# A change to a kernel

A Trainium2 kernel in Tile for eight cores. Each change is traced through the code before it is run; then its result is given, and at the end why.

## The inputs

From the reference program:

~~~python
D_MODEL = 1024
BATCH = 1
SEQ = 256
DEPTH = 1
CHUNK = 64
Q_BLOCK = 128
POOL_WINDOWS = (2, 4, 8, 16)
N_POOL_GROUPS = len(POOL_WINDOWS)
POOL_WIDTH = D_MODEL // 2
POOL_GROUP = POOL_WIDTH // N_POOL_GROUPS
N_HEADS = 4
HEAD_DIM = D_MODEL // 16
V_HEAD_DIM = 2 * HEAD_DIM
QK_WIDTH = N_HEADS * 2 * HEAD_DIM
ATTN_WIDTH = N_HEADS * V_HEAD_DIM
ROT_DIM = HEAD_DIM // 4
ROPE_THETA = 500000.0
N_BRANCHES = 2
IN_WIDTH = POOL_WIDTH + 2 * QK_WIDTH + ATTN_WIDTH + N_BRANCHES * D_MODEL
N_EXPERTS = 32
TOP_K = 4
D_EXPERT = D_MODEL
SWIGLU_LIMIT = 7.0
SWIGLU_ALPHA = 1.702
NORM_EPS = 1e-6
kernel_name = "hybrid_pool_diffattn_moe_block"
_drawn_inputs = setup_float32
def setup_float32(seed: int = 0) -> dict:
    key = jax.random.key(0)
    ks = jax.random.split(key, 26)
    f32 = jnp.float32
    nrm = lambda k, shape, sc: jax.random.normal(k, shape, f32) * sc
    L, D, E, F = DEPTH, D_MODEL, N_EXPERTS, D_EXPERT
    return {
        "x": nrm(ks[0], (BATCH, SEQ, D), 1.0),
        "mix_norm_g": 1.0 + nrm(ks[1], (L, D), 0.05),
        "w_in": nrm(ks[2], (L, D, IN_WIDTH), D ** -0.5),
        "b_branch_gate": nrm(ks[3], (L, N_BRANCHES * D), 0.02),
        "pool_w": nrm(ks[4], (L, N_POOL_GROUPS, POOL_GROUP, POOL_GROUP), POOL_GROUP ** -0.5),
        "pool_scale": 1.0 + nrm(ks[5], (L, POOL_WIDTH), 0.1),
        "pool_up": nrm(ks[6], (L, POOL_WIDTH, D), POOL_WIDTH ** -0.5),
        "q_norm_g": 1.0 + nrm(ks[7], (L, HEAD_DIM), 0.05),
        "k_norm_g": 1.0 + nrm(ks[8], (L, HEAD_DIM), 0.05),
        "lambda_q1": nrm(ks[9], (L, HEAD_DIM), 0.1),
        "lambda_k1": nrm(ks[10], (L, HEAD_DIM), 0.1),
        "lambda_q2": nrm(ks[11], (L, HEAD_DIM), 0.1),
        "lambda_k2": nrm(ks[12], (L, HEAD_DIM), 0.1),
        "subln_g": 1.0 + nrm(ks[13], (L, V_HEAD_DIM), 0.05),
        "attn_up": nrm(ks[14], (L, ATTN_WIDTH, D), ATTN_WIDTH ** -0.5),
        "w_out": nrm(ks[15], (L, D, D), D ** -0.5),
        "ffn_norm_g": 1.0 + nrm(ks[16], (L, D), 0.05),
        "router_w": nrm(ks[17], (L, D, E), D ** -0.5),
        "router_b": nrm(ks[18], (L, E), 0.01),
        "exp_w_gate": nrm(ks[19], (L, E, D, F), D ** -0.5),
        "exp_b_gate": nrm(ks[20], (L, E, F), 0.02),
        "exp_w_up": nrm(ks[21], (L, E, D, F), D ** -0.5),
        "exp_b_up": nrm(ks[22], (L, E, F), 0.02),
        "exp_w_down": nrm(ks[23], (L, E, F, D), F ** -0.5),
        "exp_b_down": nrm(ks[24], (L, E, D), 0.02),
    }
def setup_float32(seed=0):
    import zlib
    import numpy as np
    out = dict(_drawn_inputs(seed))
    spreads = {}
    factors = {'b_branch_gate': 3.16,
     'lambda_k1': 5.419,
     'exp_b_gate': 7.054,
     'exp_b_up': 8.0,
     'exp_b_down': 6.691}
    for name, (base, spread) in spreads.items():
        noise = np.random.default_rng([zlib.crc32(name.encode()), seed]).standard_normal(out[name].shape)
        drawn = base * np.exp(spread * noise) if base else spread * noise
        out[name] = __import__('jax').numpy.asarray(drawn.astype(out[name].dtype))
    for name, factor in factors.items():
        out[name] = (out[name] * factor).astype(out[name].dtype)
    return out
def setup_inputs():
    return {k: jnp.asarray(v).astype(jnp.bfloat16) for k, v in setup_float32(0).items()}
~~~

## The kernel

This version passes the check below. Parts that the changes do not touch are left out, as marked.

~~~python
import numpy as np
import ml_dtypes
import concourse.bass as bass
from concourse import mybir
BF = mybir.dt.bfloat16
F32 = mybir.dt.float32
ALU = mybir.AluOpType
ACTF = mybir.ActivationFunctionType
AX = mybir.AxisListType
ALL8 = ("core_a", "core_b", "hbm")
NE = 4
CAP = 64
THR = 64
EPS = 1e-6
DEPTH = 1 << 20
EARLY = 1 << 20
BLOCKS = ((0, 512), (512, 768), (768, 1024))
def input_shard_spec():
    return {
        "w_out": (None, ALL8[:2], None),
        "pool_up": (None, None, ALL8[:2]),
        "attn_up": (None, None, ALL8[:2]),
        "exp_w_gate": (None, ALL8, None, None),
        "exp_b_gate": (None, ALL8, None),
        "exp_w_up": (None, ALL8, None, None),
        "exp_b_up": (None, ALL8, None),
        "exp_w_down": (None, ALL8, None, None),
        "exp_b_down": (None, ALL8, None),
    }
def _tables():
    bf = ml_dtypes.bfloat16
    core = np.zeros((8, 128, 352), np.float32)
    tok = np.arange(256)
    for c in range(8):
        half = c % 2
        own = half * 128 + np.arange(128)
        w = (2, 4, 8, 16)[c // 2]
        d = own[None, :] - tok[:, None]
        a = ((d >= 0) & (d < w)) / np.minimum(own[None, :] + 1, w) - (d == 0)
        core[c, :, 0:256] = a.reshape(2, 128, 128).transpose(1, 0, 2).reshape(128, 256)
        core[c, :, 256 + half] = 1.0
        for j in range(8):
            core[c, j, 258 + j] = 1.0
        for k in range(2):
            core[c, 8 + 8 * half + 2 * (c // 2) + k, 266 + k] = 0.5
        core[c, 24 + c // 2, 268] = 1.0
        core[c, :, 269] = c % 4 in (1, 2)
        core[c, :, 270] = c % 4 in (0, 3)
        core[c, :, 271 + c // 4] = 1.0
        core[c, {1: 0, 2: 1}.get(c % 4, 2), 275] = 1.0
        core[c, 2 * half:2 * half + 2, 274] = 1.0
        for h in range(2):
            for i in range(16):
                core[c, 16 * c + i, 288 + 32 * h + 16 * h + i] = 1.0
    com = np.zeros((128, 192), np.float32)
    p = np.arange(128)
    com[:, 0:128] = np.eye(128)
    for h in range(2):
        com[:, 128 + 32 * h + 16 * h: 128 + 32 * h + 16 * h + 16] = (p[:, None] % 16 == np.arange(16)[None, :])
    rot = 16
    inv = 500000.0 ** (-np.arange(0, rot, 2, dtype=np.float32) / np.float32(rot))
    ang = np.arange(256, dtype=np.float32)[:, None] * inv[None, :].astype(np.float32)
    cs = np.concatenate([np.cos(ang), np.sin(ang)], 1).astype(np.float32)
    f = np.zeros((128, 48), np.float32)
    f[:, 0:32] = cs.reshape(2, 128, 16).transpose(1, 0, 2).reshape(128, 32)
    f[:, 32:48] = -f[:, [8, 9, 10, 11, 12, 13, 14, 15, 24, 25, 26, 27, 28, 29, 30, 31]]
    com = np.concatenate([com.astype(bf).view(np.float32), f], 1)
    msk = np.zeros((4, 512), np.float32)
    for j in range(4):
        msk[j, 0:128] = (np.arange(128) // 64 == j % 2)
        msk[j, 128:384] = np.where(tok // 64 > j, -30000.0, 0.0)
    for j in range(4):
        msk[j, 384 + 32 * j:416 + 32 * j] = 1.0
    return core.astype(bf), com, msk.astype(bf)
def kernel(tc, ins, outs):
    nc = tc.nc
    out = outs[0]
    core_np, com_np, m_np = _tables()
    t_core = nc.inline_tensor(core_np, name="t_core")
    t_com = nc.inline_tensor(com_np, name="t_com")
    t_m = nc.inline_tensor(m_np, name="t_m")
    pid = nc.sync.partition_id()
    gp = [list(range(8))]
    from contextlib import ExitStack
    with ExitStack() as st:
        cp = st.enter_context(tc.sbuf_pool(name="const", bufs=1))
        rp = st.enter_context(tc.sbuf_pool(name="recv", bufs=1))
        wp = st.enter_context(tc.sbuf_pool(name="wts", bufs=1))
        pp = st.enter_context(tc.psum_pool(name="ps", bufs=1))
        def bank(i, shape, dt=F32, name="pb"):
            return pp.tile(shape, dt, name=f"{name}", tag=f"bank{i}")
        every = rp.tile([128, 8, 128], BF, name="every")
        big = rp.tile([128, 2048], BF, name="big")
        rs1 = rp.tile([128, 2, 1024], BF, name="rs1")
        H2 = rp.tile([128, 4, 2, 256], BF, name="H2")
        comb4 = rp.tile([128, 2, 4], F32, name="comb4")
        blocks = BLOCKS
        rs2 = [big[:, 0:1024].rearrange("p (h c) -> p h c", h=2)]
        outg = [big[:, 1024:2048].rearrange("p (g c) -> p g c", c=256)]
        rcv = big[:].rearrange("p (r h d) -> p r h d", r=8, h=2)
        rs2 += [rp.tile([128, 2, hi - lo], BF, name=f"rs2_{lo}")[:] for lo, hi in blocks[1:]]
        outg += [rp.tile([128, (hi - lo) // 128, 256], BF, name=f"outg_{lo}")[:] for lo, hi in blocks[1:]]
        cc = st.enter_context(tc.collective(
            replica_groups=gp, sems=5 + 2 * len(BLOCKS),
            shared_outs=[every[:], big[:], rs1[:], H2[:], comb4[:], *rs2[1:], *outg[1:]]))
        S_Q, S_O, S_R1, S_H, S_C = cc.sems[:5]
        sems2 = [(cc.sems[5 + 2 * b], cc.sems[6 + 2 * b]) for b in range(len(blocks))]
        ones = cp.tile([128, 128], BF, name="ones")
        nc.vector.memset(ones[:], 1.0)
        half_c = cp.tile([128, 8], F32, name="half_c")
        nc.vector.memset(half_c[:], -0.5)
        epsc = cp.tile([128, 1], F32, name="epsc")
        nc.vector.memset(epsc[:], EPS)
        tl = cp.tile([128, 1], F32, name="tl")
        nc.scalar.activation(tl[:], epsc[:], ACTF.Sqrt)
        xt = cp.tile([128, 2, 1024], BF, name="xt", tag="A4", bufs=1)
        xr = ins["x"][0].rearrange("(h p) d -> p h d", p=128)
        nc.sync.dma_start(out=xt[:, 0, :], in_=xr[:, 0, :])
        comf = cp.tile([128, 144], F32, name="comf")
        nc.scalar.dma_start(out=comf[:], in_=t_com[:, :])
        com = comf[:].bitcast(BF)
        nc.scalar.dma_start(out=xt[:, 1, :], in_=xr[:, 1, :])
        rows = cp.tile([28, 128], BF, name="rows")
        nc.scalar.dma_start(out=rows[0:8, :], in_=ins["mix_norm_g"][0].rearrange("(a p) -> a p", p=128))
        nc.scalar.dma_start(out=rows[8:24, :], in_=ins["b_branch_gate"][0].rearrange("(a p) -> a p", p=128))
        nc.scalar.dma_start(out=rows[24:28, :], in_=ins["pool_scale"][0].rearrange("(a p) -> a p", p=128))
        rw = cp.tile([128, 4, 2, 32], BF, name="rw")
        nc.scalar.dma_start(out=rw[:].rearrange("p c j e -> p c (j e)"),
                          in_=ins["router_w"][0].rearrange("(c i j) e -> i c (j e)", c=4, j=2))
        rowg = cp.tile([3, 64], BF, name="rowg")
        rowb = cp.tile([8, 128], BF, name="rowb")
        nc.vector.memset(rowb[:], 0.0)
        ident = com[:, 0:128]
        onesf = cp.tile([128, 128], F32, name="onesf")
        nc.vector.memset(onesf[:], 1.0)
        ebias = cp.tile([128, 2, NE, 128], BF, name="ebias")
        bd = cp.tile([128, 1024], BF, name="bd")
        nc.vector.memset(ebias[:], 0.0)
        nc.vector.memset(bd[:], 0.0)
        w_in = ins["w_in"][0].rearrange("(a p) f -> p a f", p=128)
        wx = cp.tile([128, 8, 256], BF, name="wx", tag="q4", bufs=3)
        nc.sync.dma_start(out=wx[:], in_=w_in[:, :, bass.ds((pid % 4) * 512 + (pid // 4) * 256, 256)])
        core = cp.tile([128, 352], BF, name="core")
        nc.sync.dma_start(out=core[:], in_=t_core[bass.ds(pid, 1), :, :].rearrange("o p f -> p (o f)"))
        wg = cp.tile([128, 8, 256], BF, name="wg", tag="q4", bufs=3)
        nc.sync.dma_start(out=wg[:], in_=w_in[:, :, bass.ds((pid % 2) * 1024 + (pid // 2) * 256 + 2048, 256)])
        cf = comf[:, 96:144]
        msk = cp.tile([4, 512], BF, name="msk")
        nc.gpsimd.dma_start(out=msk[:], in_=t_m[:, :])
        nc.gpsimd.dma_start(out=rowg[0:1, :], in_=ins["q_norm_g"][:, :])
        nc.gpsimd.dma_start(out=rowg[1:2, :], in_=ins["k_norm_g"][:, :])
        nc.gpsimd.dma_start(out=rowg[2:3, :], in_=t_m[0:1, 0:64])
        nc.gpsimd.dma_start(out=rowb[0:1, :], in_=ins["subln_g"][:, :])
        for i, n in enumerate(("lambda_q1", "lambda_k1", "lambda_q2", "lambda_k2")):
            last_row = nc.gpsimd.dma_start(out=rowb[1 + i:2 + i, 0:64], in_=ins[n][:, :])
        pw = cp.tile([128, 128], BF, name="pw")
        nc.sync.dma_start(out=pw[:], in_=ins["pool_w"][0, bass.ds(pid // 2, 1)].rearrange("o c d -> c (o d)"))
        up = cp.tile([128, 4, 256], BF, name="up")
        pid_p = nc.gpsimd.partition_id()
        with tc.If(pid_p % 2 == 0) as branch:
            nc.gpsimd.dma_start(out=up[:], in_=ins["pool_up"][0].rearrange("(g p) c -> p g c", p=128))
        with branch.Else():
            nc.gpsimd.dma_start(out=up[:], in_=ins["attn_up"][0].rearrange("(g p) c -> p g c", p=128))
        wo = cp.tile([128, 2, 1024], BF, name="wo", tag="q4", bufs=3)
        nc.sync.dma_start(out=wo[:], in_=ins["w_out"][0].rearrange("(k p) d -> p k d", p=128))
        hG = [wp.tile([128, 1, 1024], BF, name=f"hG{i}", tag=f"hG{i}", bufs=1) for i in range(2)]
        hG = [t[:, 0, 512 * j:512 * j + 512].rearrange("p (k t) -> p k t", k=2) for t in hG for j in range(2)]
        wtiles = {}
        wlast = {}
        dmas = []
        def load(key, shape, src):
            t = wp.tile(shape, BF, name="w_%s_%d_%d_%d" % key, tag="w", bufs=54)
            d = nc.sync.dma_start(out=t[:], in_=src)
            dmas.append((d.ins, shape[1] * shape[2] * 256))
            total = 0
            for prev, size in reversed(dmas):
                total += size
                if total > (DEPTH if len(dmas) > 40 else EARLY):
                    tc.add_manual_dep(d.ins, prev.name, mybir.DependencyInfo(
                        mybir.DependencyClass.Sync, mybir.DependencyReason.DATA), reason="weight queue depth")
                    break
            wtiles[key] = t
        for e in range(NE):
            for k in ("exp_w_gate", "exp_w_up"):
                src = ins[k][0, e].rearrange("(a p) f -> p a f", p=128)
                for q in range(8):
                    load((k, e, q, 0), [128, 1, 1024], src[:, q:q + 1, :])
            src = ins["exp_w_down"][0, e].rearrange("(a p) f -> p a f", p=128)
            if e < NE - 1:
                for q in range(8):
                    load(("d", e, q, 0), [128, 1, 1024], src[:, q:q + 1, :])
            else:
                for b, (lo, hi) in enumerate(blocks):
                    cuts = range(0, 9, 1024 // (hi - lo))
                    for f0, f1 in zip(cuts, cuts[1:]):
                        key = ("d", e, f0, 1000 + lo)
                        load(key, [128, f1 - f0, hi - lo], src[:, f0:f1, lo:hi])
                        for f in range(f0, f1):
                            wlast[lo, f] = wtiles[key][:, f - f0, :]
        def wdown(e, f, lo):
            if e < NE - 1:
                return wtiles["d", e, f, 0][:, 0, :], 0
            return wlast[lo, f], lo
        def after(d, e):
            tc.add_manual_dep(d.ins, e.ins.name, mybir.DependencyInfo(
                mybir.DependencyClass.NoSync, mybir.DependencyReason.DATA), reason="order")
            return d
        def after_h(d):
            return after(d, hd)
        def warm(n, d, b=7):
            pd = bank(b, [128, 256], name="pd")
            for _ in range(n):
                last = nc.tensor.matmul(pd[:], ones[:], core[:, 0:256], start=True, stop=True)
                if d is not None:
                    after(last, d)
            return last
# ... lines 217 to 219 left out
        junk = cp.tile([128, 1024], BF, name="junk")
        ss1 = cp.tile([128, 2], F32, name="ss1")
        r1 = cp.tile([128, 2], F32, name="r1")
        def rsqrt_of(dst, ss, n, scale):
            nc.vector.tensor_scalar(dst, ss, scale, EPS, ALU.mult, ALU.add)
            return nc.gpsimd.tensor_tensor(dst, dst, half_c[0:dst.shape[0], 0:n], ALU.pow)
        colsT = cp.tile([128, 11], F32, name="colsT")
        gm1 = cp.tile([128, 8], F32, name="gm1")
# ... lines 228 to 230 left out
        half_f = cp.tile([128, 8], F32, name="half_f")
        nc.vector.tensor_copy(half_f[:, 0:2], core[:, 256:258])
        nc.vector.tensor_copy(half_f[:, 2:8], core[:, 269:275])
        hT = [cp.tile([128, 2, 256], BF, name=f"hT{i}", tag=f"hx{i}", bufs=1) for i in range(4)]
# ... lines 235 to 240 left out
        s3 = cp.tile([3, 128], BF, name="s3")
# ... lines 242 to 247 left out
        cm = cp.tile([128, 2, 24], F32, name="cm")
# ... lines 249 to 253 left out
        G = cp.tile([128, 2, 4, 64], F32, name="G", tag="t2", bufs=5)
        SN = cp.tile([128, 2, 4, 16], F32, name="SN")
# ... lines 256 to 268 left out
        r1q = cp.tile([128, 2], F32, name="r1q")
        nc.vector.tensor_tensor(r1q[:], r1[:], r1[:], ALU.mult)
        nc.vector.tensor_scalar(r1q[:], r1q[:], 1.0 / 64, None, ALU.mult)
        diag = cp.tile([128, 2, 128], F32, name="diag", tag="diag", bufs=1)
        for h in range(2):
            nc.vector.tensor_scalar(diag[:, h, :], ident, r1[:, h:h + 1], None, ALU.mult)
        r1x = cp.tile([128, 2, 2], F32, name="r1x")
# ... lines 276 to 284 left out
        isel = cp.tile([128, 2, 128], BF, name="isel")
        for h in range(2):
            nc.vector.tensor_scalar(isel[:, h, :], ident, half_f[:, h:h + 1], None, ALU.mult)
        uind = cp.tile([4, 128], BF, name="uind")
        after_h(nc.vector.tensor_scalar(uind[:], msk[:, 0:128], half_f[0:4, 7:8], None, ALU.mult))
        qT = cp.tile([128, 2, 128], BF, name="qT")
        nc.vector.memset(qT[:], 0.0)
        sq = cp.tile([128, 8, 64], F32, name="sq", tag="t2", bufs=5)
        qk4 = prj[:].rearrange("p h (j d) -> p (h j) d", d=64)
        nc.scalar.activation(sq[:], qk4, ACTF.Square)
        ssq = cp.tile([128, 8], F32, name="ssq")
        qn = cp.tile([128, 8, 64], F32, name="qn", tag="t2", bufs=5)
        qr = cp.tile([128, 8, 64], BF, name="qr", tag="qr", bufs=1)
        rt = cp.tile([128, 8, 16], F32, name="rt")
# ... lines 299 to 313 left out
        snd = cp.tile([128, 2, 2, 2, 2, 128], BF, name="snd", tag="B4", bufs=1)
# ... lines 315 to 324 left out
        colsB = cp.tile([128, 8], F32, name="colsB")
# ... lines 326 to 328 left out
        lp = cp.tile([64, 2], F32, name="lp")
# ... lines 330 to 332 left out
        s0 = cp.tile([8, 128], BF, name="s0")
# ... lines 334 to 336 left out
        gsub = cp.tile([128, 128], F32, name="gsub")
        after(nc.scalar.mul(gsub[:], pgs[:], 0.8), sc)
        cnt_i = cp.tile([128, 192], mybir.dt.int32, name="cnt_i", tag="ex0", bufs=1)
        after(nc.gpsimd.iota(cnt_i[:, 0:128], pattern=[[1, 128]], base=0, channel_multiplier=-1), last_row)
        nc.gpsimd.iota(cnt_i[:, 128:192], pattern=[[1, 64]], base=1, channel_multiplier=0)
        Lst = cp.tile([128, 128], BF, name="Lst")
        after(nc.vector.tensor_scalar(Lst[:], cnt_i[:, 0:128], 0.0, None, ALU.is_gt), sv)
        count = cp.tile([128, 64], F32, name="count")
        after(nc.vector.tensor_copy(count[:], cnt_i[:, 128:192]), sv)
        iota = count[:]
        if THR < CAP:
            first = cp.tile([128, 64], F32, name="first")
            nc.vector.tensor_copy(first[:], count[:])
            nc.vector.memset(first[:, THR:], -1.0)
            iota = first[:]
        le = cp.tile([128, 2], F32, name="le")
        after(nc.scalar.activation(le[:], pls[:], ACTF.Exp), sc)
        lam = cp.tile([128, 1], F32, name="lam")
# ... lines 355 to 357 left out
        rB = cp.tile([128, 256], F32, name="rB", tag="rB", bufs=1)
# ... lines 359 to 368 left out
        kT = cp.tile([128, 256], BF, name="kT")
# ... lines 370 to 381 left out
        pT = cp.tile([128, 128], BF, name="pT")
# ... lines 383 to 385 left out
        mine = cp.tile([128, 4, 2, 128], BF, name="mine")
        nc.scalar.activation(mine[:, :, 0, :], pyg[:].unsqueeze(1).to_broadcast([128, 4, 128]), ACTF.Copy, scale=colsT[:, 10:11])
        mx = cp.tile([128, 2], F32, name="mx")
        nc.vector.reduce_max(mx[:], psc[:], AX.X)
        nmx = cp.tile([128, 2], F32, name="nmx")
        nc.vector.tensor_scalar(nmx[:], mx[:], -0.125, None, ALU.mult)
        ex = cp.tile([128, 2, 256], BF, name="ex", tag="t1", bufs=1)
        sm = cp.tile([128, 2], F32, name="sm")
        eT = cp.tile([128, 2, 256], BF, name="eT", tag="qr", bufs=1)
# ... lines 395 to 407 left out
        rs = cp.tile([128, 2], F32, name="rs")
        nc.vector.reciprocal(rs[:], sm[:])
        nc.vector.tensor_tensor(rs[:, 1:2], rs[:, 1:2], lam[:], ALU.mult)
        o1 = cp.tile([128, 128], F32, name="o1")
        nc.vector.tensor_scalar(o1[:], po[:, 0, :], rs[:, 0:1], None, ALU.mult)
        nc.vector.scalar_tensor_tensor(o1[:], po[:, 1, :], rs[:, 1:2], o1[:], ALU.mult, ALU.add)
        so = cp.tile([128, 1], F32, name="so")
        nc.scalar.activation(junk[:, 0:128], o1[:], ACTF.Square, accum_out=so[:])
        rsqrt_of(so[:], so[:], 1, 1.0 / 128)
        ob = cp.tile([128, 128], BF, name="ob")
# ... lines 418 to 425 left out
        rb = cp.tile([1, 32], BF, name="rb")
        after(nc.gpsimd.dma_start(out=rb[:], in_=ins["router_b"][:, :]), pow1)
        g2r = cp.tile([4, 256], BF, name="g2r")
        after(nc.gpsimd.dma_start(out=g2r[:], in_=ins["ffn_norm_g"][0].rearrange("(c f) -> c f", c=4)), pow1)
        after(nc.gpsimd.dma_start(out=ebias[0:8, 0], in_=ins["exp_b_gate"][0].rearrange("e (a p) -> a e p", p=128)), pow1)
        after(nc.gpsimd.dma_start(out=ebias[0:8, 1], in_=ins["exp_b_up"][0].rearrange("e (a p) -> a e p", p=128)), pow1)
        after(nc.gpsimd.dma_start(out=bd[0:NE, :], in_=ins["exp_b_down"][0]), pow1)
        blk = cp.tile([128, 8, 64], BF, name="blk")
# ... lines 434 to 440 left out
        th = cp.tile([128, 2, 256], F32, name="th", tag="t2", bufs=5)
# ... lines 442 to 446 left out
        mT = cp.tile([128, 2, 256], BF, name="mT")
# ... lines 448 to 453 left out
        part = cp.tile([128, 2, 1024], BF, name="part", tag="B4", bufs=1)
# ... lines 455 to 468 left out
        for first in (True, False):
# ... lines 470 to 475 left out
            if first:
                pg2 = bank(1, [128, 256], name="pg2")
                nc.tensor.matmul(pg2[:], msk[:, 384:512], g2r[:], start=True, stop=True)
                g2b = cp.tile([128, 256], F32, name="g2b", tag="diag", bufs=1)
                after(nc.scalar.copy(g2b[:], pg2[:]), mo)
                sumq = cp.tile([128, 4, 32], F32, name="sumq")
                nc.vector.reduce_sum(sumq[:, 0, :], ident.rearrange("p (j m) -> p m j", j=4), AX.X)
                for j in range(1, 4):
                    nc.vector.tensor_copy(sumq[:, j, :], sumq[:, 0, :])
                cc.wait_inc(S_R1, 16, acquire=[rs1[:]])
        s2 = cp.tile([128, 2], F32, name="s2")
        nc.scalar.activation(junk[:, 0:256], px2[:], ACTF.Square, accum_out=s2[:, 0:1])
        x2 = cp.tile([128, 256], F32, name="x2")
        nc.vector.tensor_copy(x2[:], px2[:])
        ps2 = bank(1, [128, 1], name="ps2")
        nc.tensor.matmul(ps2[:], sumq[:].rearrange("p j m -> p (j m)"), s2[:, 0:1], start=True, stop=True)
        xg = cp.tile([128, 256], F32, name="xg", tag="rB", bufs=1)
        nc.vector.tensor_scalar(s2[:, 1:2], ps2[:], 1.0 / 1024, EPS, ALU.mult, ALU.add)
        nc.gpsimd.tensor_tensor(s2[:, 1:2], s2[:, 1:2], half_c[:, 0:1], ALU.pow)
        nc.vector.tensor_tensor(xg[:], x2[:], g2b[:], ALU.mult)
        h2 = cp.tile([128, 256], BF, name="h2")
        nc.vector.tensor_scalar(h2[:], xg[:], s2[:, 1:2], None, ALU.mult)
        cc.remote_dma_broadcast_einops(H2[:].rearrange("p q h c -> p (q h) c"), h2[:], remote_sem=S_H,
                                       repeat="R (g p) c -> S (R p) g c", sizes={"p": 16})
        h2l = cp.tile([128, 256], BF, name="h2l")
        nc.vector.scalar_tensor_tensor(h2l[:], xg[:], s2[:, 1:2], h2[:], ALU.mult, ALU.subtract)
        ph2 = bank(2, [128, 4, 128], BF, name="ph2")
        for j in range(4):
            nc.tensor.transpose(ph2[:, j, :], (h2, h2l)[j // 2][:, j % 2::2], ident)
        h2T = cp.tile([128, 4, 128], BF, name="h2T", tag="t1", bufs=1)
        nc.vector.tensor_copy(h2T[:], ph2[:])
        pl = bank(3, [32, 32], name="pl")
        nc.tensor.matmul(pl[:], ones[0:1, 0:32], rb[:], start=True, stop=False)
        for q in range(4):
            for j in range(4):
                mm = nc.tensor.matmul(pl[:], h2T[:, j, 32 * q:32 * q + 32], rw[:, q, j % 2, :], start=False,
                                      stop=q == 3 and j == 3)
        warm(20, mm)
        lg = cp.tile([32, 32], F32, name="lg")
        nc.vector.tensor_copy(lg[:], pl[:])
        m8 = cp.tile([32, 8], F32, name="m8")
        nc.vector.max(m8[:], lg[:])
        i8 = cp.tile([32, 8], mybir.dt.uint32, name="i8")
        nc.vector.max_index(i8[:], m8[:], lg[:])
        i4 = cp.tile([32, 4], F32, name="i4")
        nc.vector.tensor_scalar(i4[:], i8[:, 0:4], 1.0, None, ALU.add)
        nm = cp.tile([32, 1], F32, name="nm")
        nc.vector.tensor_scalar(nm[:], m8[:, 0:1], -1.0, None, ALU.mult)
        e4 = cp.tile([32, 4], F32, name="e4")
        se = cp.tile([32, 1], F32, name="se")
        nc.scalar.activation(e4[:], m8[:, 0:4], ACTF.Exp, bias=nm[:], accum_out=se[:])
        nc.vector.reciprocal(se[:], se[:])
        oh = cp.tile([32, 4, 32], F32, name="oh")
        nc.vector.tensor_tensor(oh[:], count[0:32, 0:32].unsqueeze(1).to_broadcast([32, 4, 32]),
                                i4[:].unsqueeze(2).to_broadcast([32, 4, 32]), ALU.is_equal)
        nc.vector.tensor_tensor(oh[:], oh[:], e4[:].unsqueeze(2).to_broadcast([32, 4, 32]), ALU.mult)
        cb = cp.tile([32, 32], F32, name="cb")
        nc.vector.reduce_sum(cb[:], oh[:].rearrange("p k e -> p e k"), AX.X)
        nc.vector.tensor_scalar(cb[:], cb[:], se[:], None, ALU.mult)
        cc.remote_dma_broadcast_einops(comb4[:], cb[:], remote_sem=S_C, rearrange="R (h p) (S e) -> S (R p) h e",
                                       sizes={"p": 16, "e": 4})
        cc.wait_inc(S_H, 16, acquire=[H2[:]])
        cc.wait_inc(S_C, 16, acquire=[comb4[:]])
        sel = cp.tile([128, 2, 4], BF, name="sel")
        nc.vector.tensor_scalar(sel[:], comb4[:], 0.0, None, ALU.is_gt)
        ppos = bank(0, [128, 2, 4], name="ppos")
        nc.tensor.matmul(ppos[:, 0, :], Lst[:], sel[:, 0, :], start=True, stop=True)
        nc.tensor.matmul(ppos[:, 1, :], ones[:], sel[:, 0, :], start=True, stop=False)
        nc.tensor.matmul(ppos[:, 1, :], Lst[:], sel[:, 1, :], start=False, stop=True)
        pcnt = bank(3, [128, 4], name="pcnt")
        for h in range(2):
            nc.tensor.matmul(pcnt[:], ones[:], sel[:, h, :], start=h == 0, stop=h == 1)
        nover = cp.tile([128, 8], F32, name="nover")
        over = cp.tile([128, 4, 4], F32, name="over")
        for k in range(4):
            nc.vector.tensor_scalar(over[:, :, k], pcnt[:], float(THR + CAP * k), None, ALU.is_gt)
        nc.vector.reduce_sum(nover[:, 0:4], over[:], AX.X)
        nc.vector.reduce_sum(nover[:, 4:5], over[:].rearrange("p e k -> p (e k)"), AX.X)
        nover_i = cp.tile([128, 8], mybir.dt.int32, name="nover_i")
        nc.vector.tensor_copy(nover_i[:, 0:5], nover[:, 0:5])
        slot = cp.tile([128, 8], F32, name="slot")
        nc.vector.scalar_tensor_tensor(slot[:], ppos[:].rearrange("p h e -> p (h e)"), 1.0,
                                       sel[:].rearrange("p h e -> p (h e)"), ALU.add, ALU.mult)
        P = cp.tile([128, 2, 4 * CAP], BF, name="P")
        for e in range(NE):
            nc.vector.tensor_tensor(P[:, :, CAP * e:CAP * e + CAP], iota.unsqueeze(1).to_broadcast([128, 2, CAP]),
                                    slot[:].rearrange("p (h e) -> p h e", h=2)[:, :, e:e + 1].to_broadcast([128, 2, CAP]),
                                    ALU.is_equal)
        P8 = P[:].rearrange("p h (e s) -> p (h e) s", e=4)
        cw = cp.tile([128, 8], F32, name="cw")
        nc.vector.tensor_scalar(cw[:], comb4[:].rearrange("p h e -> p (h e)"), 0.5, None, ALU.mult)
        Pw = cp.tile([128, 2, 4 * CAP], BF, name="Pw")
        cpad = cp.tile([128, 2, 128], BF, name="cpad")
        nc.vector.memset(cpad[:], 0.0)
        XT = []
        def gather(e):
            px = bank(2 + e, [128, 8, CAP], name=f"pxt{e}")
            x_ = cp.tile([128, 8, CAP], BF, name=f"XT{e}", tag=f"hx{e}", bufs=1)
            for i in range(2):
                for a in range(4 * i, 4 * i + 4):
                    for h in range(2):
                        nc.tensor.matmul(px[:, a, :], H2[:, a // 2, h, 128 * (a % 2):128 * (a % 2) + 128], P[:, h, CAP * e:CAP * e + CAP],
                                         start=h == 0, stop=h == 1)
                if i == 0:
                    nc.vector.tensor_copy(x_[:, 0:4, :], px[:, 0:4, :])
                else:
                    nc.scalar.copy(x_[:, 4:8, :], px[:, 4:8, :])
            XT.append(x_)
        gather(0)
        gather(1)
        def gate_up(e, bias, wpiece, xs):
            res = []
            for j, k in enumerate(("exp_w_gate", "exp_w_up")):
                if e == 1 and j == 1:
                    overflow()
                ps = bank(j, [128, 512], name=f"pgu{e}_{j}")
                nc.tensor.matmul(ps[:], bias(j), blk[:].rearrange("p f s -> p (f s)"), start=True, stop=False, skip_group_check=True)
                for a in range(8):
                    w = wpiece(k, a)
                    for f in range(8):
                        mm = nc.tensor.matmul(ps[:, 64 * f:64 * f + 64], w[:, 128 * f:128 * f + 128],
                                         xs(a), start=False, stop=a == 7, skip_group_check=True)
                res.append(ps)
            if e == NE - 1:
                warm(11, mm, 2)
            pg_, pu_ = res
            a_ = cp.tile([128, 8, CAP], BF, name="ae", tag="ae", bufs=2)
            swiglu(pg_[:], pu_[:], a_[:].rearrange("p f s -> p (f s)"), 128)
            return a_
        def swiglu(pg_, pu_, dst, n):
            g = cp.tile([n, 512], F32, name="ge", tag="q4", bufs=3)
            nc.vector.tensor_scalar(g[:], pg_, 7.0, None, ALU.min)
            t = cp.tile([n, 512], F32, name="te", tag="q4", bufs=3)
            nc.scalar.activation(t[:], g[:], ACTF.Tanh, scale=0.851)
            u = cp.tile([n, 512], F32, name="ue", tag="q4", bufs=3)
            nc.vector.tensor_scalar(u[:], pu_, 7.0, -7.0, ALU.min, ALU.max)
            nc.vector.scalar_tensor_tensor(t[:], t[:], 1.0, g[:], ALU.add, ALU.mult)
            nc.vector.scalar_tensor_tensor(dst, u[:], 1.0, t[:], ALU.add, ALU.mult)
        part2 = [cp.tile([128, 2, hi - lo], BF, name=f"part2_{lo}", tag=("A4", "hx0", "hx1")[i], bufs=1) for i, (lo, hi) in enumerate(blocks)]
        fin = [cp.tile([128, 256], BF, name=f"fin_{lo}") for lo, hi in blocks]
        orr = out[0].rearrange("(h p) d -> p h d", p=128)
        def overflow():
            total = nc.values_load(nover_i[0:1, 4:5], min_val=0, max_val=16)
            with tc.If(total > 0):
                with tc.For_i(0, NE, 1) as e:
                    rest = cp.tile([128, 2], F32, name="rest")
                    nc.vector.tensor_scalar(rest[:], slot[:].rearrange("p (h e) -> p h e", h=2)[:, :, bass.ds(e, 1)]
                                            .rearrange("p h o -> p (h o)"), float(-THR), None, ALU.add)
                    we = cp.tile([128, 2], F32, name="we")
                    nc.vector.tensor_copy(we[:], cw[:].rearrange("p (h e) -> p h e", h=2)[:, :, bass.ds(e, 1)]
                                          .rearrange("p h o -> p (h o)"))
                    eb = [cp.tile([1, 1024], BF, name=f"eb{j}", tag="t2", bufs=5) for j in range(2)]
                    for j, k in enumerate(("exp_b_gate", "exp_b_up")):
                        nc.gpsimd.dma_start(out=eb[j][:], in_=ins[k][0, bass.ds(e, 1), :])
                    n_e = nc.values_load(nover_i[0:1, bass.ds(e, 1)], min_val=0, max_val=4)
                    with tc.For_i(0, n_e, 1):
                        Po = cp.tile([128, 2, CAP], BF, name="Po")
                        Pwo = cp.tile([128, 2, CAP], BF, name="Pwo")
                        for h in range(2):
                            nc.vector.tensor_scalar(Po[:, h, :], count[:], rest[:, h:h + 1], None, ALU.is_equal)
                            nc.vector.tensor_scalar(Pwo[:, h, :], Po[:, h, :], we[:, h:h + 1], None, ALU.mult)
                        nc.vector.tensor_scalar(rest[:], rest[:], float(-CAP), None, ALU.add)
                        pxo = bank(2, [128, 8, CAP], name="pxo")
                        for a in range(8):
                            for h in range(2):
                                nc.tensor.matmul(pxo[:, a, :], H2[:, a // 2, h, 128 * (a % 2):128 * (a % 2) + 128], Po[:, h, :],
                                                 start=h == 0, stop=h == 1)
                        XO = cp.tile([128, 8, CAP], BF, name="XO", tag="hx0", bufs=1)
                        nc.vector.tensor_copy(XO[:], pxo[:])
                        pto = bank(3, [128, 256], BF, name="pto")
                        for i in range(2):
                            for h in range(2):
                                nc.tensor.transpose(pto[64 * i:64 * i + 64, 128 * h:128 * h + 128], Pwo[:, h, :], ident)
                        PTo = cp.tile([128, 256], BF, name="PTo", tag="qr", bufs=1)
                        nc.vector.tensor_copy(PTo[:], pto[:])
                        def piece(k, q):
                            t = cp.tile([128, 2, 1024], BF, name="wo_piece", tag="A4" if q % 2 == 0 else "B4", bufs=1)
                            nc.gpsimd.dma_start(out=t[:], in_=ins[k][0, bass.ds(e, 1), 256 * q:256 * q + 256, :]
                                                .rearrange("o (a p) f -> p (o a) f", p=128))
                            return t
                        pgu = [bank(2 + j, [128, 512], name=f"pgo{j}") for j in range(2)]
                        for j, k in enumerate(("exp_w_gate", "exp_w_up")):
                            for n in range(2):
                                nc.tensor.matmul(pgu[j][64 * n:64 * n + 64, :], ones[0:1, 0:64],
                                                 eb[j][:, 512 * n:512 * n + 512], start=True, stop=False, skip_group_check=True)
                            for q in range(4):
                                w = piece(k, q)
                                for i in range(2):
                                    for n in range(2):
                                        nc.tensor.matmul(pgu[j][64 * n:64 * n + 64, :], XO[:, 2 * q + i, :],
                                                         w[:, i, 512 * n:512 * n + 512],
                                                         start=False, stop=q == 3 and i == 1, skip_group_check=True)
                        as_ = cp.tile([128, 512], BF, name="as_", tag="t2", bufs=5)
                        swiglu(pgu[0][:], pgu[1][:], as_[:], 128)
                        pao = bank(2, [128, 8, CAP], BF, name="pao")
                        for f in range(8):
                            r = 64 * (f // 4)
                            nc.tensor.transpose(pao[:, f, :], as_[r:r + 64, 128 * (f % 4):128 * (f % 4) + 128],
                                                ident[r:r + 64, r:r + 64])
                        ao = cp.tile([128, 8, CAP], BF, name="ao", tag="ae", bufs=2)
                        nc.vector.tensor_copy(ao[:], pao[:])
                        yo_ = bank(3, [128, 512], name="yo_")
                        for q in range(4):
                            w = piece("exp_w_down", q)
                            for n in range(2):
                                for i in range(2):
                                    nc.tensor.matmul(yo_[64 * n:64 * n + 64, :], ao[:, 2 * q + i, :],
                                                     w[:, i, 512 * n:512 * n + 512], start=q == 0 and i == 0,
                                                     stop=q == 3 and i == 1, skip_group_check=True)
                        yo = cp.tile([128, 512], BF, name="yo", tag="t2", bufs=5)
                        nc.vector.tensor_copy(yo[:], yo_[:])
                        for n in range(2):
                            for h in range(2):
                                nc.tensor.matmul(acc[h][n][:], PTo[64 * n:64 * n + 64, 128 * h:128 * h + 128],
                                                 yo[64 * n:64 * n + 64, :], start=False, stop=False,
                                                 skip_group_check=True)
        flip = [0]
        def evac(dst, src):
            flip[0] ^= 1
            if flip[0]:
                nc.vector.tensor_copy(dst, src)
            else:
                nc.scalar.copy(dst, src)
        def tables():
            gather(2)
            gather(3)
            nc.vector.tensor_tensor(Pw[:].rearrange("p h (e s) -> p (h e) s", e=4), P8,
                                    cw[:].unsqueeze(2).to_broadcast([128, 8, CAP]), ALU.mult)
            nc.vector.tensor_copy(cpad[:, :, 0:4], comb4[:])
            pwt = [bank(6 + i, [128, 2, 256], BF, name=f"pwt{i}") for i in range(2)]
            pct = bank(2, [128, 256], BF, name="pct")
            for e in (0, 2, 3):
                for i in range(2):
                    es = i if e == 0 else e
                    for h in range(2):
                        nc.tensor.transpose(pwt[e // 2][64 * i:64 * i + 64, e % 2, 128 * h:128 * h + 128],
                                            Pw[:, h, CAP * es:CAP * es + CAP], ident)
            for h in range(2):
                nc.tensor.transpose(pct[:, 128 * h:128 * h + 128], cpad[:, h, :], ident)
            PwT = cp.tile([128, 4, 256], BF, name="PwT")
            for i in range(2):
                nc.vector.tensor_copy(PwT[:, 2 * i:2 * i + 1 + i, :], pwt[i][:, 0:1 + i])
            combT = cp.tile([128, 256], BF, name="combT")
            nc.scalar.copy(combT[:], pct[:])
            acc = [[bank(4 + 2 * h + n, [128, 512], name=f"acc{h}{n}") for n in range(2)] for h in range(2)]
            for h in range(2):
                for n in range(2):
                    nc.tensor.matmul(acc[h][n][:], combT[:, 128 * h:128 * h + 128], bd[:, 512 * n:512 * n + 512],
                                     start=True, stop=False, skip_group_check=True)
            return PwT, acc
        for e in range(NE):
            act = gate_up(e, lambda j: ebias[:, j, e, :], lambda k, a: wtiles[k, e, a, 0][:, 0, :],
                          lambda a: XT[e][:, a, :])
            if e == 0:
                PwT, acc = tables()
                act0 = act
                continue
            yb = [bank(2 + n, [128, 512], name=f"yb{e}{n}") for n in range(2)]
            y = cp.tile([128, 1024], BF, name="y", tag="t2", bufs=5)
            last = e == NE - 1
            if last:
                continue
            for q in range(8 if e == 1 else 4):
                for n in range(2):
                    lo, hi = 512 * n, 512 * n + 512
                    for i in range(2):
                        if e == 1:
                            w = wdown(i, q, lo)[0]
                            nc.tensor.matmul(yb[n][64 * i:64 * i + 64, :], (act0, act)[i][:, q, :], w[:, lo:hi],
                                             start=q == 0, stop=q == 7, skip_group_check=True)
                            continue
                        w, off = wdown(e, 2 * q + i, lo)
                        nc.tensor.matmul(yb[n][64 * i:64 * i + 64, :], act[:, 2 * q + i, :], w[:, lo:hi],
                                         start=q == 0, stop=q == 3, skip_group_check=True)
            for n in range(2):
                evac(y[:, 512 * n:512 * n + 512], yb[n][:])
            for n in range(2):
                for h in range(2):
                    nc.tensor.matmul(acc[h][n][:], PwT[:, e if e > 1 else 0, 128 * h:128 * h + 128],
                                     y[:, 512 * n:512 * n + 512], start=False, stop=False, skip_group_check=True)
        free = iter((2, 3, 0, 1))
        quarters = [[(c, bank(next(free), [128, 256], name=f"yl{c}")) for c in range(lo, hi, 256)] for lo, hi in blocks]
        prev = None
        def order(d):
            nonlocal prev
            if prev is not None:
                after(d, prev)
            prev = d
        def down(b, q0, q1):
            lo = blocks[b][0]
            ds = []
            for q in range(q0, q1):
                for c, yq in quarters[b]:
                    for i in range(2):
                        w = wdown(e, 2 * q + i, lo)[0]
                        order(nc.tensor.matmul(yq[64 * i:64 * i + 64, :], act[:, 2 * q + i, :], w[:, c - lo:c - lo + 256],
                                               start=q == 0, stop=q == 3, skip_group_check=True))
        def scatter(b):
            lo, hi = blocks[b]
            n = lo // 512
            cols = slice(lo - 512 * n, hi - 512 * n)
            for j, (c, yq) in enumerate(quarters[b]):
                if j == 0:
                    nc.scalar.copy(y[:, c:c + 256], yq[:])
                else:
                    nc.vector.tensor_copy(y[:, c:c + 256], yq[:])
            for h in range(2):
                order(nc.tensor.matmul(acc[h][n][:, cols], PwT[:, e, 128 * h:128 * h + 128], y[:, lo:hi],
                                       start=False, stop=True, skip_group_check=True))
            nc.scalar.copy(part2[b][:, 0, :], acc[0][n][:, cols])
            nc.vector.tensor_copy(part2[b][:, 1, :], acc[1][n][:, cols])
            cc.remote_dma_broadcast_einops(rs2[b], part2[b][:], remote_sem=sems2[b][0],
                                           rearrange="R (S p) h c -> S (R p) h c")
        down(0, 0, 4)
        warm(3, prev, 0)
        scatter(0)
        down(1, 0, 4)
        down(2, 0, 2)
        scatter(1)
        down(2, 2, 4)
        scatter(2)
        for b, (blo, bhi) in enumerate(blocks):
            s_r, s_o = sems2[b]
            cc.wait_inc(s_r, 16, acquire=[rs2[b]])
            q0, q1 = blo // 256, bhi // 256
            rows_ = slice(32 * q0, 32 * q1)
            pf = bank(2 + b % 2, [128, 256], name=f"pf{b}")
            for q in range(q0, q1):
                for h in range(2):
                    sm_ = nc.tensor.matmul(pf[32 * q:32 * q + 32, :], com[:, 128 + 32 * h:160 + 32 * h],
                                     rs2[b][:, h, 256 * q - blo:256 * q - blo + 256], start=h == 0, stop=h == 1,
                                     skip_group_check=True)
                    after(sm_, prev)
            nc.vector.tensor_tensor(fin[b][rows_, :], pf[rows_, :], x2[rows_, :], ALU.add)
            cc.remote_dma_broadcast_einops(outg[b], fin[b][rows_, :], remote_sem=s_o, repeat="R (g p) c -> S (R p) g c", sizes={"p": 16})
            cc.wait_inc(s_o, 16, acquire=[outg[b]])
            for q in range(q0, q1):
                nc.sync.dma_start(out=orr[:, :, 256 * q:256 * q + 256], in_=outg[b][:, 2 * (q - q0):2 * (q - q0) + 2, :])
~~~

## The check

Each version is built for the chip and then run in the instruction-level simulator with its race detector on. The run must end, and the outputs must be finite and agree with the reference within bounds. A version can fail by a data race, a semaphore race, a deadlock, NaN or inf, wrong values, a read of memory that it has not written, or a refusal by the build. The simulator fills memory that was never written with NaN and refuses most reads of bytes that still belong to an earlier tile. Tile gives a tile its slot at its first write; tiles of one tag take their slots in the order in which the code first writes them, while other ready work may be reordered; a deadlock over slots is found when the kernel is built. The race detector takes semaphore waits and drains, with what follows from them, as order. Queue order serves between TensorE's matmuls and transposes, except in the row-tile case below; on another engine it does not order a compute instruction's write after an earlier compute instruction's read, whatever the distance. It also counts as data races, when nothing orders them, two engines on one PSUM bank and 32-partition quadrant, reads included; two matmuls from different row tiles of one tiling mode into one bank and quadrant; and two Pool instructions in which different Q7 cores both read or both write the same 16 partitions, the cores being counted from each operand's start partition. A wait on an engine's compute instruction covers its earlier compute instructions. Most reads of SBUF or PSUM bytes last written under another tensor's name are refused, padding included.

## Change 1, to the kernel above

~~~diff
--- before.py
+++ after.py
@@ -10,7 +10,7 @@
 ALL8 = ("core_a", "core_b", "hbm")
 NE = 4
 CAP = 64
-THR = 64
+THR = 24
 EPS = 1e-6
 DEPTH = 1 << 20
 EARLY = 1 << 20
~~~

### Trace

1. The diff has one hunk: `THR = 64` becomes `THR = 24`.
   - It makes `if THR < CAP` true, adding tile `first` [128, 64] F32 (256 B per partition) and pointing `iota` at it.
   - It moves the thresholds `float(THR + CAP * k)` in `over`.
   - It moves the offset `float(-THR)` in `rest`.
   - Through `nover_i`, it decides whether the body of `overflow()` runs, which uses banks 2 to 7 and tags t2, hx0, qr, A4, B4, q4 and ae.

2. New tile `first`. `tensor_copy(first[:], count[:])` writes all 64 columns, then `memset(first[:, THR:], -1.0)` rewrites 24..63. Both are Vector writes, and Tile tracks the overlap. Could the later `for first in (True, False)` break it? `iota = first[:]` is taken before that rebinding, so the operand of the P comparison is still the tile. `slot` is 0 for an unselected token and never -1, so columns 24..63 of each expert's P are zero. Closed by `iota = first[:]`.

3. Counts. Thresholds are 24, 88, 152 and 216. An expert with 32 tokens gives nover 1; one with 100 gives 2; 256 gives 4. The sum stays within `max_val=16` and each entry within `max_val=4`. In the block, `rest` = slot - 24: slot 25 gives 1 and matches `count` 1; slot 88 gives 64; then 64 is subtracted for the next trip. Slot 24 gives 0 and unselected gives -24, so neither matches. No token is lost or doubled.

4. Does the block run? 256 tokens times 4 choices over 32 experts averages 32 per expert, so some expert must exceed 24. On that core `total > 0` and its inner loop makes at least one trip. The block was already built at THR 64, where it needs an expert above 64 tokens, twice the mean. Its code must now be judged as executed code.

5. Storage at the call, e = 1 and j = 1. Bank 0 holds `pgu1_0`; bank 1 is allocated after `overflow()`; banks 4 to 7 hold `acc`, opened in `tables()`. The block's own tiles use only 2 and 3. XO takes hx0 after XT0, which expert 0 has finished reading; XT1 in hx1 is untouched. Pieces alternate A4 and B4 after `xt` and `part`. No live data is displaced by these lines.

6. Arithmetic. XO chunk a holds features 128a + p, and piece q holds rows 256q + 128i + p, so chunk 2q + i agrees. `pgu` rows 64n + s hold features 512n onward; `as_[r:r + 64, 128 * (f % 4)...]` with r = 64 * (f // 4) selects chunk f. `we` carries the same 0.5 as `cw`. Values agree if the writes land in order.

7. TensorE row tiles. The final scatter reads `PTo[64 * n:64 * n + 64, ...]`: n = 0 is row tile 0 into banks 4 and 6, n = 1 is row tile 64 into banks 5 and 7. Each bank receives one row tile, so it closes. The `pto` transposes contract over all 128 rows, so they close too.

8. `pao = bank(2, [128, 8, CAP], BF)` is 1024 B, one bank. Its transposes read `as_[r:r + 64, ...]` against `ident[r:r + 64, r:r + 64]`, so K is 64 and the output is 128 partitions by 64 columns.
   - f = 0..3: r = 0, row tile 0, byte columns 0..511.
   - f = 4..7: r = 64, row tile 64, byte columns 512..1023.

   Both halves use the same 64-row mode, and both write bank 2 in all four quadrants. Are f = 3 and f = 4 ordered? They follow one another with only loop arithmetic between, with no manual dependency and no other engine's access. The Trainium skill's PSUM page says different row tiles may not access one bank at the same time, and that software must synchronise them. Disjoint columns do not help, since the conflict is by bank and quadrant. Tile gives two TensorE instructions queue order alone, which does not serve across row tiles. The suspicion stands.

9. Remaining places. `yo_` contracts over 128 rows into column halves 0 and 64. The bias matmuls use only row 0 of `ones` and `eb`. `swiglu` writes t, g and u before reading them. Nothing earlier or worse is seen there.

10. Forecast: the first pass and the overflow arithmetic are consistent, but lowering the threshold makes the overflow body run. Its `pao` transposes then send row tiles 0 and 64 into one PSUM bank and quadrant unordered. A data race is expected on the first inner trip. The remaining doubt is whether the builder orders that pair unseen.

Verdict before the run: it fails with a data race (chance of passing: 23 in 100).

### Result

The version failed with a data race.

~~~text
concourse.bass_interp.WorkerRaceCondition: Worker process crashed during simulation: 1 (exit code 1), 2 (exit code 1), 3 (exit code 1), 4 (exit code 1), 5 (exit code 1), 6 (exit code 1), 7 (exit code 1), 8 (exit code 1)
Worker 1 raised bass_rust.PsumBankConflict: PSUM bank conflict (core 0): PE WRITE(pao_1390) and the earlier PE WRITE(pao_1390) both use PSUM bank 4, partitions 0-31, and nothing orders them: the earlier instruction is PE instruction #1171 and engine PE is only synchronized with PE instructions through #1163. PSUM collision: two Tensor Engine matmuls from different row tiles (stationary operands at SBUF partitions 0 and 64, tiling mode 64x128) write the same PSUM bank quadrant (partitions 0-127 and 0-127) without ordering. The PE array runs different row tiles of one tiling mode concurrently; o [cut]
Prior Instruction I-1394 :  PE Matmult out=[dt.bfloat16@pao_1390_set+192:[[512, 128], [1, 64]]] in=[dt.bfloat16@comf_130_set:[[288, 64], [1, 64]], dt.bfloat16@as__1381_set+384:[[512, 64], [1, 128]]] start_tensor_calc=True stop_tensor_calc=True is_transpose=True tile_size=(64, 128) tile_position=(0, 0) ldweights=False  layer=timed_kernel
Current Instruction I-1395 :  PE Matmult out=[dt.bfloat16@pao_1390_set+256:[[512, 128], [1, 64]]] in=[dt.bfloat16@comf_130_set+18496:[[288, 64], [1, 64]], dt.bfloat16@as__1381_set+32768:[[512, 64], [1, 128]]] start_tensor_calc=True stop_tensor_calc=True is_transpose=True tile_size=(64, 128) tile_position=(64, 0) ldweights=False  layer=timed_kernel
Prior Instruction Traceback:
File "kernel.py", line 727, in kernel
act = gate_up(e, lambda j: ebias[:, j, e, :], lambda k, a: wtiles[k, e, a, 0][:, 0, :],
File "kernel.py", line 590, in gate_up
overflow()
File "kernel.py", line 673, in overflow
nc.tensor.transpose(pao[:
~~~

## Trying a fix

Step 8 found it. Instructions I-1394 and I-1395 are its f = 3 and f = 4: `pao_1390` offsets 192 and 256, tile positions (0, 0) and (64, 0), physical bank 4. A repair must keep both halves in one row tile; transposing all 128 partitions does.

~~~diff
--- before.py
+++ after.py
@@ -668,11 +668,10 @@
                         as_ = cp.tile([128, 512], BF, name="as_", tag="t2", bufs=5)
                         swiglu(pgu[0][:], pgu[1][:], as_[:], 128)
-                        pao = bank(2, [128, 8, CAP], BF, name="pao")
-                        for f in range(8):
-                            r = 64 * (f // 4)
-                            nc.tensor.transpose(pao[:, f, :], as_[r:r + 64, 128 * (f % 4):128 * (f % 4) + 128],
-                                                ident[r:r + 64, r:r + 64])
+                        pao = bank(2, [128, 4, 128], BF, name="pao")
+                        for f in range(4):
+                            nc.tensor.transpose(pao[:, f, :], as_[:, 128 * f:128 * f + 128], ident)
                         ao = cp.tile([128, 8, CAP], BF, name="ao", tag="ae", bufs=2)
-                        nc.vector.tensor_copy(ao[:], pao[:])
+                        nc.vector.tensor_copy(ao[:].rearrange("p (n f) s -> p f n s", n=2),
+                                              pao[:].rearrange("p f (n s) -> p f n s", n=2))
                         yo_ = bank(3, [128, 512], name="yo_")
                         for q in range(4):
~~~

Four transposes now contract over all 128 partitions, so no second row tile enters the bank. Output column 64n + s of block f holds feature chunk 4n + f, which the copy places at `ao[:, 4n + f, s]`. The bank still holds 1024 bytes per partition. The later 64-row scatter keeps each row tile in its own banks. What remains is a fault later in the newly executed body, or the rearranged copy being refused. Chance of passing: 82 in 100.

The patched version passed the check.

The run passed with `THR = 24` kept, so the pair of row tiles is gone and the overflow values agree with the reference; it was not run on a chip. The patch cures the fault: all four transposes use one row tile, and no wait is added. It gives up the 64-row transposes and nothing of the change. No other printed place needs mending. The new transposes and the rearranged copy, which stand in one hunk, were tested only together. Keeping both halves in one row tile is one repair, not a must as written before the run: a bank for each row tile, or a real wait between the two, would also remove the fault.

## Why change 1 failed

The deciding rule is in the Trainium skill's PSUM page and in the message: different row tiles of one tiling mode may not write one bank and quadrant at once, and software must order them. Different columns do not help. The passing kernel at 64 held the same lines; that they stayed idle there for these inputs is likely, as no printed count shows it.

The hazard is one of the chip too: for TensorE writes from different row tiles of one tiling mode into one bank and quadrant, that page reports error 1004 at four or more fp32 columns per matmul and silently wrong sums at 1-2. This kernel was not run on one.

The trace in hindsight. Step 8 decided it: it named `pao`, the pair f = 3 and f = 4, row tiles 0 and 64 and the missing order. Step 4 supplied the reason the body executes.

The bank numbers in steps 5 and 8 are those of the code's tags. The message says bank 4 for `pao`, whose tag is `bank2`; both writes it names are to `pao`, so this is no clash with the `acc` tile of tag `bank4`. The recount holds: thresholds 24, 88, 152 and 216; slot 88 gives 64; `pao` is 8 × 64 × 2 = 1024 B, split at byte 512.

The doubt in step 10, whether the builder orders the pair, is settled by the message: PE is synchronized only through #1163, and the earlier write is #1171. That failing run does not test the overflow arithmetic in steps 3 and 6; the patched version, which still has `THR = 24`, supports it. Step 8 rested on no left-out line. Step 5 did where it let the pieces follow `xt` and `part`, whose readers are not printed; the patched version supports it there.

To carry over. When a changed constant makes a rarely taken branch run, check its matmuls and transposes as new code: where two that only queue order separates take their operands from different row tiles of one tiling mode and write one PSUM bank and quadrant, give each row tile its own bank, put a real wait between them, or contract over all 128 partitions so that one row tile remains.
